# A change to a kernel

A Trainium2 kernel in Tile for eight cores. Each change is traced through the code before it is run; then its result is given, and at the end why.

## The inputs

From the reference program:

~~~python
D_MODEL = 2048
BATCH = 1
SEQ = 256
DEPTH = 2
CHUNK = 64
N_MIXERS = 2
N_GDN_LAYERS = (DEPTH + 1) // 2
N_S5_LAYERS = DEPTH // 2
GDN_K_HEADS = 16
GDN_V_HEADS = 32
GDN_HEAD_K = 128
GDN_HEAD_V = 128
GDN_CONV = 4
GDN_KEY_DIM = GDN_K_HEADS * GDN_HEAD_K
GDN_VAL_DIM = GDN_V_HEADS * GDN_HEAD_V
GDN_CONV_DIM = 2 * GDN_KEY_DIM + GDN_VAL_DIM
GDN_PROJ_DIM = GDN_CONV_DIM + GDN_VAL_DIM + 2 * GDN_V_HEADS
S5_GROUP_CH = 16
S5_GROUPS = D_MODEL // S5_GROUP_CH
S5_STATE = 64
FF_DIM = 4 * D_MODEL
PLE_DIM = 256
NORM_EPS = 1e-6
L2_EPS = 1e-6
kernel_name = 'hybrid_gdn_s5_stream_encoder'
~~~

## The kernel

This version passes the check below. Parts that the changes do not touch are left out, as marked.

~~~python
import math
import concourse.bass as bass
from concourse import mybir
AF = mybir.ActivationFunctionType
ALU = mybir.AluOpType
BF = mybir.dt.bfloat16
F32 = mybir.dt.float32
I32 = mybir.dt.int32
PSUM = bass.MemoryType.PSUM
G8 = [list(range(8))]
MESH = ("core_a", "core_b", "hbm")
P = 128
D = 2048
EPS = 1e-6
# ... lines 15 to 36 left out
def bc(ap, axis, n):
    a = ap.unsqueeze(axis)
    shape = list(a.shape)
    shape[axis] = n
    return a.to_broadcast(shape)
def kernel(tc, ins, outs):
    nc = tc.nc
    V, A, T, PL, SY = nc.vector, nc.scalar, nc.tensor, nc.gpsimd, nc.sync
    out = outs[0]
    pid = SY.partition_id()
    pa = A.partition_id()
    from contextlib import ExitStack
    with ExitStack() as es:
        cp = es.enter_context(tc.tile_pool(name="const", bufs=1))
        wp = es.enter_context(tc.tile_pool(name="wts", bufs=1))
        ges = ExitStack()
        banks = {"m": ges.enter_context(tc.tile_pool(name="pm", bufs=3, space=PSUM)),
                 "g": ges.enter_context(tc.tile_pool(name="pg", bufs=5, space=PSUM))}
        def mmbank(h=None):
            p = banks["m"] if h is None else banks["m"][h]
            return p.tile([P, 512], F32, name="mmb", tag="mm")
        def gbank(dtype=F32, h=None):
            p = banks["g"] if h is None else banks["g"][h]
            return p.tile([P, 512 if dtype == F32 else 1024], dtype, name="gb", tag="g")
        ap_ = ges.enter_context(tc.tile_pool(name="gdn", bufs=1))
        pools = {"tmp": ges.enter_context(tc.tile_pool(name="gtmp", bufs=2))}
        def tmp(shape, dtype, tag, bufs=None):
            return pools["tmp"].tile(shape, dtype, name=tag, tag=tag, bufs=bufs)
        def ftmp(shape, nm):
            return tmp(shape, F32, "f", 3) if math.prod(shape) > 128 * 256 else tmp(shape, F32, "e", 4)
        wba_all = ap_.tile([P, 16, 64], BF, name="wba_all")
        cdiag = ap_.tile([P, 32, P], BF, name="cdiag")
        pre = ap_.tile([P, 8, 260], BF, name="pre")
        bb = ap_.tile([P, 2, 16, 16], F32, name="bb")
        Cc = ap_.tile([P, 2, 16, 16], F32, name="Cc")
        brow = ap_.tile([P, 2, 16, 16], BF, name="brow")
        crw = ap_.tile([P, 2, 2, 2, 64], BF, name="crw")
        lamr = ap_.tile([16, 2, 2, 64], BF, name="lamr")
        lsb = ap_.tile([P, 16], BF, name="lsb")
        ALs = ap_.tile([P, 2, 4, 4, P], BF, name="ALs")
# ... lines 77 to 80 left out
        wkq = wp.tile([P, 8320], BF, name="wkq", tag="w01")
        w_in = [wkq[:, 0:4096].rearrange("p (k c) -> p k c", k=16), wkq[:, 4096:8192].rearrange("p (k c) -> p k c", k=16)]
        for i in range(2, 6):
            wv = wp.tile([P, 16, 256], BF, name=f"wv{i}", tag=f"w{i}")
            w_in.append(wv[:])
        wsrc = ins["gdn_w_in"][0].rearrange("(k p) c -> p k c", p=P)
        SY.dma_start(out=w_in[0], in_=wsrc[:, :, bass.ds(pid * 256 + 2048, 256)])
        SY.dma_start(out=w_in[1], in_=wsrc[:, :, bass.ds(pid * 256, 256)])
        SY.dma_start(out=wba_all[:], in_=wsrc[:, :, 12288:12352])
        for i in range(2):
            SY.dma_start(out=w_in[2 + i],
                         in_=wsrc[:, :, bass.ds(pid * 512 + 4096 + i * 256, 256)])
        for i in range(2):
            SY.dma_start(out=w_in[4 + i],
# ... lines 95 to 106 stand in the diff
        for i, nm in enumerate(("s5_lam_re", "s5_lam_im")):
# ... lines 108 to 113 stand in the diff
        PL.affine_select(out=identf[:], in_=identf[:], pattern=[[-1, P]], compare_op=ALU.not_equal,
                         fill=1.0, base=0, channel_multiplier=1)
        ident = cp.tile([P, P], BF, name="ident")
        V.tensor_copy(ident[:], identf[:])
        ones = cp.tile([P, P], BF, name="ones")
        V.memset(ones[:], 1.0)
        onesf = ap_.tile([P, P], F32, name="onesf")
        V.memset(onesf[:], 1.0)
        Uf = cp.tile([P, P], F32, name="Uf")
        PL.affine_select(out=Uf[:], in_=onesf[:], pattern=[[1, P]], compare_op=ALU.is_ge,
                         fill=0.0, base=0, channel_multiplier=-1)
        lowc = ap_.tile([P, P], BF, name="lowc")
        PL.affine_select(out=lowc[:], in_=ones[:], pattern=[[-1, P]], compare_op=ALU.is_ge,
                         fill=0.0, base=0, channel_multiplier=1)
        lows = ap_.tile([P, P], BF, name="lows")
        PL.affine_select(out=lows[:], in_=ones[:], pattern=[[-1, P]], compare_op=ALU.is_gt,
                         fill=0.0, base=0, channel_multiplier=1)
        def blockmask(dst, bs, src):
            nb = P // bs
            PL.affine_select(out=dst, in_=src, pattern=[[-bs, nb], [0, bs]], compare_op=ALU.is_ge,
                             fill=0.0, base=0, channel_multiplier=1)
            PL.affine_select(out=dst, in_=dst, pattern=[[bs, nb], [0, bs]], compare_op=ALU.is_ge,
                             fill=0.0, base=bs - 1, channel_multiplier=-1)
        msk = ap_.tile([P, 4, P], BF, name="msk")
        for i, bs in enumerate((16, 32, 64)):
            blockmask(msk[:, i, :], bs, lows[:])
        mL = ap_.tile([P, 4, P], BF, name="mL")
        V.tensor_copy(mL[:, 0, :], msk[:, 0, :])
        V.tensor_tensor(out=mL[:, 1, :], in0=msk[:, 1, :], in1=msk[:, 0, :], op=ALU.subtract)
        V.tensor_tensor(out=mL[:, 2, :], in0=msk[:, 2, :], in1=msk[:, 1, :], op=ALU.subtract)
# ... lines 144 to 154 stand in the diff
        g_fin = cst2[:, 8:10]
        d_col = cst2[:, 10:12]
        g_mix1 = cst2[:, 12:14]
        def rsqrt(dst, src, n, tag):
            y = tmp([P, n], F32, tag + "y", 3)
            V.tensor_scalar(out=y[:].bitcast(I32), in0=src.bitcast(I32), scalar1=-0.5,
                            scalar2=float(0x5F3759DF), op0=ALU.mult, op1=ALU.add)
            xh = tmp([P, n], F32, tag + "x")
            V.tensor_scalar(out=xh[:], in0=src, scalar1=-0.5, scalar2=None, op0=ALU.mult)
            for it in range(3):
                a = tmp([P, n], F32, tag + "a")
                V.tensor_tensor(out=a[:], in0=y[:], in1=y[:], op=ALU.mult)
                V.tensor_tensor(out=a[:], in0=a[:], in1=xh[:], op=ALU.mult)
                y2 = dst if it == 2 else tmp([P, n], F32, tag + "y", 3)[:]
                V.scalar_tensor_tensor(out=y2, in0=a[:], scalar=1.5, in1=y[:], op0=ALU.add, op1=ALU.mult)
                if it < 2:
                    class _Y:
                        def __init__(s, v): s.v = v
                        def __getitem__(s, k): return s.v
                    y = _Y(y2)
        def rowb(col, ps_slice):
            T.matmul(ps_slice, lhsT=col.to_broadcast([P, P]), rhs=identf[:], start=True, stop=True)
        xT = wp.tile([P, 16, 256], BF, name="xT", tag="oB1")
        for h in range(2):
            for q in range(2):
                pt = gbank(BF)
                for k in range(8):
                    T.transpose(pt[:, k * P:(k + 1) * P], xs[:, h, (q * 8 + k) * P:(q * 8 + k + 1) * P], ident[:])
                V.tensor_tensor(out=xT[:, q * 8:(q + 1) * 8, h * P:(h + 1) * P],
                                in0=pt[:].rearrange("p (k t) -> p k t", k=8),
                                in1=bc(g_mix0[:, q * 8:(q + 1) * 8], 2, P), op=ALU.mult)
        xss = ap_.tile([P, 2, 2], F32, name="xss")
        for h in range(2):
            for q in range(2):
                junk = tmp([P, 1024], BF, "t2k", 4)
                A.activation(junk[:], xs[:, h, q * 1024:(q + 1) * 1024], AF.Square, accum_out=xss[:, h, q:q + 1])
        xms = ap_.tile([P, 2], F32, name="xms")
        V.tensor_tensor(out=xms[:], in0=xss[:, :, 0], in1=xss[:, :, 1], op=ALU.add)
        V.tensor_scalar(out=xms[:], in0=xms[:], scalar1=1.0 / D, scalar2=EPS, op0=ALU.mult, op1=ALU.add)
        r0 = ap_.tile([P, 2], F32, name="r0")
        rsqrt(r0[:], xms[:], 2, "r0")
        r0row = ap_.tile([P, 256], F32, name="r0row")
        pr = gbank()
# ... lines 198 to 488 stand in the diff
        def s5t(shape, nm, dtype=F32):
            return ap_.tile(shape, dtype, name=nm)
        lam = s5t([P, 2, 16], "lam")
        pl_ = gbank(BF)
        for i in range(2):
            T.transpose(pl_[:, i * 16:(i + 1) * 16], lamr[:, i, :, :].rearrange("p a b -> p (a b)"), ident[0:16, 0:16])
        V.tensor_copy(lam[:].rearrange("p a b -> p (a b)"), pl_[:, 0:32])
        lre, lim = lam[:, 0, :], lam[:, 1, :]
        stp = s5t([P, 16], "stp")
        A.activation(stp[:], lsb[:], AF.Exp)
        ar = s5t([P, 16], "ar")
        ai = s5t([P, 16], "ai")
        V.tensor_tensor(out=ar[:], in0=lre, in1=stp[:], op=ALU.mult)
        V.tensor_tensor(out=ai[:], in0=lim, in1=stp[:], op=ALU.mult)
# ... lines 503 to 508 left out
        V.tensor_scalar(out=kk_[:], in0=ai[:], scalar1=1.0 / (2 * math.pi), scalar2=MAGIC, op0=ALU.mult, op1=ALU.add)
        V.tensor_scalar(out=kk_[:], in0=kk_[:], scalar1=-MAGIC, scalar2=None, op0=ALU.add)
        red = s5t([P, 16], "red")
        V.scalar_tensor_tensor(out=red[:], in0=kk_[:], scalar=-6.28125, in1=ai[:], op0=ALU.mult, op1=ALU.add)
        V.scalar_tensor_tensor(out=red[:], in0=kk_[:], scalar=-(2 * math.pi - 6.28125), in1=red[:], op0=ALU.mult,
                               op1=ALU.add)
        V.tensor_scalar(out=red[:], in0=red[:], scalar1=-3.1415925, scalar2=3.1415925, op0=ALU.max, op1=ALU.min)
# ... lines 516 to 519 left out
        V.tensor_tensor(out=sh[:], in0=sh[:], in1=sh[:], op=ALU.mult)
        V.tensor_scalar(out=u1[:, 0, :], in0=sh[:], scalar1=-2.0, scalar2=1.0, op0=ALU.mult, op1=ALU.add)
# ... lines 522 to 543 left out
        V.tensor_tensor(out=den[:], in0=lre, in1=lre, op=ALU.mult)
        V.tensor_tensor(out=t_[:], in0=lim, in1=lim, op=ALU.mult)
        V.tensor_tensor(out=den[:], in0=den[:], in1=t_[:], op=ALU.add)
        V.reciprocal(den[:], den[:])
        il = s5t([P, 2, 16], "il")
        V.tensor_tensor(out=il[:, 0, :], in0=lre, in1=den[:], op=ALU.mult)
        V.scalar_tensor_tensor(out=il[:, 1, :], in0=lim, scalar=-1.0, in1=den[:], op0=ALU.mult, op1=ALU.mult)
        nre = s5t([P, 16], "nre")
        V.tensor_scalar(out=nre[:], in0=L[:, 0, :, 1], scalar1=-1.0, scalar2=None, op0=ALU.add)
# ... lines 553 to 580 left out
        cmul(u2[:, 0, :], u2[:, 1, :], (u1[:, 0, :], u1[:, 1, :]), (u1[:, 0, :], u1[:, 1, :]), [P, 16], PL, "u2")
        cmul(u4[:, 0, 0, :], u4[:, 1, 0, :], (u2[:, 0, :], u2[:, 1, :]), (u2[:, 0, :], u2[:, 1, :]), [P, 16], PL, "u4")
        PL.memset(cosT[:, :, 0:1], 1.0)
        PL.memset(sinT[:, :, 0:1], 0.0)
        for k in range(6):
            n = 1 << k
            ub = (bc(u4[:, 0, k, :], 2, n), bc(u4[:, 1, k, :], 2, n))
            cmul(cosT[:, :, n:2 * n], sinT[:, :, n:2 * n], (cosT[:, :, 0:n], sinT[:, :, 0:n]), ub, [P, 16, n], PL,
                 f"ph{k}")
            if k < 5:
                cmul(u4[:, 0, k + 1, :], u4[:, 1, k + 1, :], (u4[:, 0, k, :], u4[:, 1, k, :]),
# ... lines 592 to 597 stand in the diff
        hT = []
        pt = gbank(BF)
        for h in range(2):
            for j in range(2):
                T.transpose(pt[:, (h * 2 + j) * P:(h * 2 + j + 1) * P], xsl[:, h, j * P:(j + 1) * P], ident[:])
        for h in range(2):
            t = cp.tile([P, 2, P], F32, name=f"hT{h}", tag=f"hT{h}", bufs=2)
            V.tensor_copy(t[:], pt[:, h * 256:(h + 1) * 256].rearrange("p (j t) -> p j t", j=2))
            hT.append(t)
        for h in range(2):
            S = st[h]
            pv_ = gbank(BF)
            for hd in range(4):
# ... lines 611 to 616 left out
        def gdn_out(h, pO):
            sq = tmp([P, 4, P], BF, "sq")
# ... lines 619 to 646 left out
        for kh in range(2):
# ... lines 648 to 650 left out
        for hd in range(4):
# ... lines 652 to 657 left out
        for hd in range(4):
# ... lines 659 to 664 left out
        def sumsq(h, pl):
            sq = tmp([P, 2, P], BF, f"q{h}", 4)
# ... lines 667 to 672 left out
        def send_h(h, g):
            pl = tmp([P, 258], BF, f"q{h}", 4)
# ... lines 675 to 699 left out
        def stage_wout(h):
            ps = mmbank(h)
# ... lines 702 to 708 left out
        def stage_mlp(h, rc, up, dn):
            act = ap_.tile([P, 8, P], BF, name=f"act{h}", tag=f"act{h}")
            for grp in range(2):
                ps = mmbank(h)
# ... lines 713 to 725 left out
            for dg in range(4):
                ps = mmbank(h)
# ... lines 728 to 736 left out
        def stage_red(h, rs, r2row):
            ps = mmbank(h)
# ... lines 739 to 746 left out
        def prep_ple(l, pw, pl):
            pt = gbank(BF, 0)
# ... lines 749 to 753 left out
            ps = mmbank(0)
# ... lines 755 to 761 left out
        def stage_gate(h, rc, gw, pp):
            rr = norm_row(h, rc)
            ps = mmbank(h)
# ... lines 765 to 779 left out
        lp = es.enter_context(tc.tile_pool(name="late", bufs=1, reuse_waits="tile"))
        ap_ = lp
        pools["tmp"] = es.enter_context(tc.tile_pool(name="ltmp", bufs=2, reuse_waits="tile"))
# ... lines 783 to 789 left out
        SY.dma_start(out=s5wi[:], in_=ins["s5_w_in"][0].rearrange("(k p) c -> p k c", p=P))
# ... lines 791 to 795 left out
        def stage_s5(h, rc):
            rr = norm_row(h, rc)
            ps = mmbank(h)
# ... lines 799 to 807 left out
            for j in range(2):
                for g in range(8):
                    c0 = (j * 8 + g) * 32
# ... lines 811 to 857 left out
            pl = tmp([P, 256], BF, f"q{h}", 4)
# ... lines 859 to 862 left out
        def stage_s5out(h, rg):
            ps = mmbank(h)
# ... lines 865 to 912 left out
        PL.affine_select(out=mask8[:], in_=ones[:, 0:8], pattern=[[-16, 8]], compare_op=ALU.is_ge, fill=0.0, base=0,
                         channel_multiplier=1)
        PL.affine_select(out=mask8[:], in_=mask8[:], pattern=[[16, 8]], compare_op=ALU.is_ge, fill=0.0, base=15,
                         channel_multiplier=-1)
# ... lines 917 to 937 left out
        PL.affine_select(out=Jm[:], in_=Jm[:], pattern=[[-1, P]], compare_op=ALU.not_equal, fill=1.0, base=-64,
                         channel_multiplier=1)
        PL.affine_select(out=Jm[:], in_=Jm[:], pattern=[[-1, P]], compare_op=ALU.not_equal, fill=-1.0, base=64,
                         channel_multiplier=1)
# ... lines 942 to 964 left out
~~~

## The check

Each version is built for the chip and then run in the instruction-level simulator with its race detector on. The run must end, and the outputs must be finite and agree with the reference within bounds. A version can fail by a data race, a semaphore race, a deadlock, NaN or inf, wrong values, a read of memory that it has not written, or a refusal by the build. The simulator fills memory that was never written with NaN and refuses most reads of bytes that still belong to an earlier tile. Tile gives a tile its slot at its first write; tiles of one tag take their slots in the order in which the code first writes them, while other ready work may be reordered; a deadlock over slots is found when the kernel is built.

## Change 1, to the kernel above

~~~diff
--- before.py
+++ after.py
@@ -95,12 +95,13 @@
                          in_=wsrc[:, :, bass.ds(pid * 512 + 8192 + i * 256, 256)])
         xsl = ap_.tile([P, 2, 256], BF, name="xsl")
         crow = ap_.tile([64, P], BF, name="crow")
-        A.dma_start(out=crow[0:16, :], in_=ins["norm_mix"][0].rearrange("(k p) -> k p", p=P))
+        crow0 = ap_.tile([16, P], BF, name="crow0")
+        A.dma_start(out=crow0[:], in_=ins["norm_mix"][0].rearrange("(k p) -> k p", p=P))
         conv = ins["gdn_conv_w"][0]
-        for r0_, J, base, mul in ((17, 2, 2048, 256), (25, 2, 0, 256), (33, 4, 4096, 512)):
-            for j in range(J):
-                A.dma_start(out=crow[r0_ + 4 * j:r0_ + 4 * j + 4, :], in_=conv[:, bass.ds(pa * mul + base + j * P, P)])
-        A.dma_start(out=crow[16:17, :], in_=ins["gdn_o_norm"][:, :])
+        crowc = ap_.tile([4, 1024], BF, name="crowc")
+        for c0, J, base, mul in ((0, 2, 2048, 256), (256, 2, 0, 256), (512, 4, 4096, 512)):
+            A.dma_start(out=crowc[:, c0:c0 + J * P], in_=conv[:, bass.ds(pa * mul + base, J * P)])
+        A.dma_start(out=crow[0:1, :], in_=ins["gdn_o_norm"][:, :])
         alog = cp.tile([P, 2, 4], BF, name="alog")
         A.dma_start(out=alog[:, 0, :], in_=ins["gdn_a_log"][0].partition_broadcast(P))
         A.dma_start(out=alog[:, 1, :], in_=ins["gdn_dt_bias"][0].partition_broadcast(P))
@@ -108,6 +109,12 @@
             for u in range(2):
                 PL.dma_start(out=lamr[:, i, u, :], in_=ins[nm][0])
         PL.dma_start(out=lsb[:], in_=ins["s5_log_step"][0].partition_broadcast(P))
+        for i, nm in enumerate(("s5_b_re", "s5_b_im")):
+            for u in range(2):
+                PL.dma_start(out=brow[u * 64:(u + 1) * 64, i, :, :], in_=ins[nm][0].rearrange("g p c -> p g c"))
+        for i, nm in enumerate(("s5_c_re", "s5_c_im")):
+            for u in range(2):
+                PL.dma_start(out=crw[:, i, :, u, :], in_=ins[nm][0].rearrange("(j g) c p -> (g c) j p", j=2))
         crow2 = ap_.tile([16, P], BF, name="crow2")
         identf = cp.tile([P, P], F32, name="identf")
         PL.memset(identf[:], 0.0)
@@ -144,11 +151,11 @@
         V.tensor_tensor(out=mL[:, 3, :], in0=lows[:], in1=msk[:, 2, :], op=ALU.subtract)
         cst = cp.tile([P, 64], F32, name="cst")
         pst = gbank(BF)
-        T.transpose(pst[:, 0:49], crow[0:49, :], ident[0:49, 0:49])
-        V.tensor_copy(cst[:, 0:49], pst[:, 0:49])
+        T.transpose(pst[:, 0:16], crow0[:], ident[0:16, 0:16])
+        V.tensor_copy(cst[:, 0:16], pst[:, 0:16])
         g_mix0 = cst[:, 0:16]
-        o_col = cst[:, 16:17]
-        cvw = cst[:, 17:49]
+        cvw = cst[:, 16:48]
+        o_col = cst[:, 48:49]
         cst2 = cp.tile([P, 14], F32, name="cst2")
         g_mlp = [cst2[:, 0:2], cst2[:, 2:4]]
         g_ple = [cst2[:, 4:6], cst2[:, 6:8]]
@@ -198,291 +205,15 @@
         for h in range(2):
             rowb(r0[:, h:h + 1], pr[:, h * P:(h + 1) * P])
         V.tensor_copy(r0row[:], pr[:, 0:256])
-        for i in range(16):
-            V.tensor_scalar(out=cdiag[:, i, :], in0=ident[:], scalar1=cvw[:, i:i + 1], scalar2=None, op0=ALU.mult)
-        for i in range(16, 32):
-            PL.tensor_scalar(out=cdiag[:, i, :], in0=ident[:], scalar1=cvw[:, i:i + 1], scalar2=None, op0=ALU.mult)
-        V.memset(pre[:, :, 0:4], 0.0)
-        qkv = ap_.tile([P, 8, 256], BF, name="qkv")
-        zs = ap_.tile([P, 4, 256], BF, name="zs")
-        def proj(pair, ps):
-            for t in range(2):
-                for k in range(16):
-                    T.matmul(ps[:, t * 256:(t + 1) * 256], lhsT=w_in[pair][:, k, t * P:(t + 1) * P], rhs=xT[:, k, :],
-                             start=(k == 0), stop=(k == 15))
-        r0b = bc(r0row[:], 1, 2)
-        def project(pair):
-            ps = mmbank()
-            proj(pair, ps)
-            ps3 = ps[:].rearrange("p (t n) -> p t n", t=2)
-            if pair < 4:
-                V.tensor_tensor(out=pre[:, pair * 2:pair * 2 + 2, 4:260], in0=ps3, in1=r0b, op=ALU.mult)
-                pc = mmbank()
-                for t in range(2):
-                    ti = pair * 2 + t
-                    for tap in range(4):
-                        T.matmul(pc[:, t * 256:(t + 1) * 256], lhsT=cdiag[:, ti * 4 + tap, :],
-                                 rhs=pre[:, ti, 1 + tap:257 + tap], start=(tap == 0), stop=(tap == 3))
-                th = tmp([P, 512], F32, "t2k", 4)
-                A.activation(th[:], pc[:], AF.Tanh, scale=0.5)
-                V.scalar_tensor_tensor(out=qkv[:, pair * 2:pair * 2 + 2, :].rearrange("p a b -> p (a b)"),
-                                       in0=th[:], scalar=1.0, in1=pc[:], op0=ALU.add, op1=ALU.mult)
-            else:
-                zr = tmp([P, 512], F32, "t2k", 4)
-                V.tensor_tensor(out=zr[:].rearrange("p (t n) -> p t n", t=2), in0=ps3, in1=r0b, op=ALU.mult)
-                th = tmp([P, 512], F32, "t2k", 4)
-                A.activation(th[:], zr[:], AF.Tanh, scale=0.5)
-                zt = tmp([P, 512], F32, "t2k", 4)
-                V.scalar_tensor_tensor(out=zt[:], in0=th[:], scalar=1.0, in1=zr[:], op0=ALU.add, op1=ALU.mult)
-                V.tensor_scalar(out=zs[:, (pair - 4) * 2:(pair - 4) * 2 + 2, :].rearrange("p a b -> p (a b)"),
-                                in0=zt[:], scalar1=o_col[:, 0:1], scalar2=0.5, op0=ALU.mult, op1=ALU.mult)
-        for pair in range(2):
-            project(pair)
-        wba = ap_.tile([P, 16, 8], BF, name="wba")
-        pv = V.partition_id()
-        V.tensor_copy(wba[:, :, 0:4], wba_all[:, :, bass.ds(pv * 4, 4)])
-        V.tensor_copy(wba[:, :, 4:8], wba_all[:, :, bass.ds(pv * 4 + 32, 4)])
-        pba = gbank()
-        for h in range(2):
-            for k in range(16):
-                T.matmul(pba[:, h * 8:(h + 1) * 8], lhsT=xT[:, k, h * P:(h + 1) * P], rhs=wba[:, k, :],
-                         start=(k == 0), stop=(k == 15))
-        ba = ap_.tile([P, 2, 8], F32, name="ba")
-        for h in range(2):
-            V.tensor_scalar(out=ba[:, h, :], in0=pba[:, h * 8:(h + 1) * 8], scalar1=r0[:, h:h + 1], scalar2=None,
-                            op0=ALU.mult)
-        beta = ap_.tile([P, 2, 4], F32, name="beta")
-        A.activation(beta[:], ba[:, :, 0:4], AF.Tanh, scale=0.5)
-        V.tensor_scalar(out=beta[:], in0=beta[:], scalar1=0.5, scalar2=0.5, op0=ALU.mult, op1=ALU.add)
-        nbeta = ap_.tile([P, 2, 4], F32, name="nbeta")
-        V.tensor_scalar(out=nbeta[:], in0=beta[:], scalar1=-1.0, scalar2=None, op0=ALU.mult)
-        hbeta = ap_.tile([P, 2, 4], F32, name="hbeta")
-        V.tensor_scalar(out=hbeta[:], in0=beta[:], scalar1=0.5, scalar2=None, op0=ALU.mult)
-        gg = ap_.tile([P, 2, 4], F32, name="gg")
-        sa = ap_.tile([P, 2, 4], F32, name="sa")
-        sb_ = ap_.tile([P, 2, 4], F32, name="sb_")
-        V.tensor_tensor(out=sa[:], in0=ba[:, :, 4:8], in1=bc(alog[:, 1, :], 1, 2), op=ALU.add)
-        V.tensor_scalar(out=sb_[:], in0=sa[:], scalar1=-1.0, scalar2=None, op0=ALU.mult)
-        V.tensor_tensor(out=sb_[:], in0=sb_[:], in1=sa[:], op=ALU.min)
-        ea = ap_.tile([P, 4], F32, name="ea")
-        A.activation(ea[:], alog[:, 0, :], AF.Exp)
-        A.activation(sb_[:], sb_[:], AF.Exp)
-        A.activation(sb_[:], sb_[:], AF.Ln, bias=1.0)
-        V.scalar_tensor_tensor(out=sa[:], in0=sa[:], scalar=0.0, in1=sb_[:], op0=ALU.max, op1=ALU.add)
-        V.scalar_tensor_tensor(out=gg[:], in0=sa[:], scalar=-1.0, in1=bc(ea[:], 1, 2), op0=ALU.mult, op1=ALU.mult)
-        def allgather(o, i, h):
-            with tc.collective(replica_groups=G8, shared_outs=[o], sems=1, stream=f"s{h}") as cc:
-                (recv,) = cc.sems
-                inc = cc.remote_dma_broadcast_einops(o, i, remote_sem=recv, repeat="R p f -> S p R f")
-                cc.wait_inc(recv, inc, acquire=[o])
-        def alltoall(o, i, h):
-            with tc.collective(replica_groups=G8, shared_outs=[o], sems=1, stream=f"s{h}") as cc:
-                (recv,) = cc.sems
-                inc = cc.remote_dma_broadcast_einops(o, i, remote_sem=recv, rearrange="R p S f -> S p R f")
-                cc.wait_inc(recv, inc, acquire=[o])
-        kq = qkv[:, 0:4, :]
-        rkq = ap_.tile([P, 2, 4], F32, name="rkq")
-        pss = gbank()
-        for h in range(2):
-            sq = tmp([P, 4, P], BF, "sq")
-            A.activation(sq[:], kq[:, :, h * P:(h + 1) * P], AF.Square, scale=0.5)
-            for t in range(4):
-                T.matmul(pss[:, h * 4 + t:h * 4 + t + 1], lhsT=sq[:, t, :], rhs=ones[:, 0:1], start=True, stop=True)
-        sse = ap_.tile([P, 8], F32, name="sse")
-        V.tensor_scalar(out=sse[:], in0=pss[:, 0:8], scalar1=EPS, scalar2=None, op0=ALU.add)
-        rsqrt(rkq[:].rearrange("p a b -> p (a b)"), sse[:], 8, "rk")
-        V.tensor_scalar(out=rkq[:, :, 0:2], in0=rkq[:, :, 0:2], scalar1=0.5, scalar2=None, op0=ALU.mult)
-        V.tensor_scalar(out=rkq[:, :, 2:4], in0=rkq[:, :, 2:4], scalar1=0.5 * 128 ** -0.5, scalar2=None, op0=ALU.mult)
-        pgc = gbank()
-        for h in range(2):
-            T.matmul(pgc[:, h * 4:h * 4 + 4], lhsT=Uf[:], rhs=gg[:, h, :], start=True, stop=True)
-        gc = ap_.tile([P, 2, 4], F32, name="gc")
-        V.tensor_copy(gc[:].rearrange("p a b -> p (a b)"), pgc[:, 0:8])
-        nbeg = ap_.tile([P, 4], F32, name="nbeg")
-        A.activation(nbeg[:], gc[:, 1, :], AF.Exp)
-        V.tensor_tensor(out=nbeg[:], in0=nbeg[:], in1=nbeta[:, 1, :], op=ALU.mult)
-        st = [dict(), dict()]
-        for h in range(2):
-            S = st[h]
-            tsl = slice(h * P, (h + 1) * P)
-            prr = gbank()
-            for t in range(4):
-                rowb(rkq[:, h, t:t + 1], prr[:, t * P:(t + 1) * P])
-            kqn = ap_.tile([P, 4, P], BF, name=f"kqn{h}")
-            V.tensor_tensor(out=kqn[:], in0=prr[:].rearrange("p (t n) -> p t n", t=4), in1=kq[:, :, tsl], op=ALU.mult)
-            S["kqn"] = kqn
-            pR = gbank()
-            for hd in range(4):
-                T.matmul(pR[:, hd * P:(hd + 1) * P], lhsT=gg[:, h, hd:hd + 1].to_broadcast([P, P]), rhs=Uf[:],
-                         start=True, stop=True)
-            dec = tmp([P, 4, P], F32, "t2k", 4)
-            for hd in range(4):
-                V.tensor_scalar(out=dec[:, hd, :], in0=pR[:, hd * P:(hd + 1) * P], scalar1=gc[:, h, hd:hd + 1],
-                                scalar2=0.0, op0=ALU.subtract, op1=ALU.max)
-            if h == 1:
-                egr = ap_.tile([P, 4, P], BF, name="egr")
-                A.activation(egr[:], pR[:].rearrange("p (a b) -> p a b", a=4), AF.Exp)
-            else:
-                dl = ap_.tile([P, 4], F32, name="dl")
-                V.tensor_tensor(out=dl[:], in0=pR[:, 127:512:128], in1=gc[:, 0, :], op=ALU.subtract)
-                A.activation(dl[:], dl[:], AF.Exp)
-            decb = tmp([P, 4, P], BF, "decb")
-            A.activation(decb[:], dec[:], AF.Exp, scale=-1.0)
-            pkk = gbank()
-            for kh in range(2):
-                T.matmul(pkk[:, kh * P:(kh + 1) * P], lhsT=kqn[:, kh, :], rhs=kqn[:, kh, :], start=True, stop=True)
-            for kh in range(2):
-                T.matmul(pkk[:, (2 + kh) * P:(3 + kh) * P], lhsT=kqn[:, 2 + kh, :], rhs=kqn[:, kh, :],
-                         start=True, stop=True)
-            An = tmp([P, 4, P], BF, "An")
-            for hd in range(4):
-                V.scalar_tensor_tensor(out=An[:, hd, :], in0=pkk[:, (hd // 2) * P:(hd // 2 + 1) * P],
-                                       scalar=nbeta[:, h, hd:hd + 1], in1=decb[:, hd, :], op0=ALU.mult, op1=ALU.mult)
-            QK = tmp([P, 4, P], BF, "QK")
-            for kh in range(2):
-                V.tensor_tensor(out=QK[:, 2 * kh:2 * kh + 2, :],
-                                in0=bc(pkk[:, (2 + kh) * P:(3 + kh) * P], 1, 2),
-                                in1=decb[:, 2 * kh:2 * kh + 2, :], op=ALU.mult)
-            PL.tensor_tensor(out=QK[:], in0=QK[:], in1=bc(lowc[:], 1, 4), op=ALU.mult)
-            lev = []
-            for i in range(4):
-                AL = ALs[:, h, i, :, :]
-                eng = PL if i >= 2 else V
-                eng.tensor_tensor(out=AL, in0=An[:], in1=bc(mL[:, i, :], 1, 4), op=ALU.mult)
-                lev.append(AL)
-            S["lev"] = lev
-            pq = gbank(BF)
-            for hd in range(4):
-                T.transpose(pq[:, hd * P:(hd + 1) * P], QK[:, hd, :], ident[:])
-            QKT = ap_.tile([P, 4, P], BF, name=f"QKT{h}")
-            A.activation(QKT[:].rearrange("p a b -> p (a b)"), pq[:, 0:512], AF.Copy)
-            S["QKT"] = QKT
-            Mt = lev[0]
-            pt = gbank(BF)
-            for hd in range(4):
-                T.transpose(pt[:, hd * P:(hd + 1) * P], Mt[:, hd, :], ident[:])
-            M1 = ap_.tile([P, 4, P], BF, name=f"M1_{h}")
-            A.activation(M1[:].rearrange("p a b -> p (a b)"), pt[:, 0:512], AF.Copy)
-            S["M"], S["Mt"] = M1, Mt
-            if h == 0:
-                pkt = gbank(BF)
-                for kh in range(2):
-                    T.transpose(pkt[:, kh * P:(kh + 1) * P], kqn[:, kh, :], ident[:])
-                kd = ap_.tile([P, 4, P], BF, name="kd")
-                for hd in range(4):
-                    V.tensor_scalar(out=kd[:, hd, :], in0=pkt[:, (hd // 2) * P:(hd // 2 + 1) * P],
-                                    scalar1=dl[:, hd:hd + 1], scalar2=None, op0=ALU.mult)
-            else:
-                qg = ap_.tile([P, 4, P], BF, name="qg")
-                for kh in range(2):
-                    V.tensor_tensor(out=qg[:, 2 * kh:2 * kh + 2, :], in0=bc(kqn[:, 2 + kh, :], 1, 2),
-                                    in1=egr[:, 2 * kh:2 * kh + 2, :], op=ALU.mult)
-        def mm4(lhs, rhs, both=None):
-            ps = gbank()
-            for hd in range(4):
-                T.matmul(ps[:, hd * P:(hd + 1) * P], lhsT=lhs[:, hd, :], rhs=rhs[:, hd, :], start=True, stop=True)
-            return ps[:].rearrange("p (a b) -> p a b", a=4)
-        identb = bc(ident[:], 1, 4)
-        scr = wp.tile([P, 8320], BF, name="scr", tag="w01")
-        scr_n = [0]
-        def newt(nm):
-            if scr_n[0] < 16:
-                scr_n[0] += 1
-                o = (scr_n[0] - 1) * 512
-                return scr[:, o:o + 512].rearrange("p (a b) -> p a b", a=4)
-            return tmp([P, 4, P], BF, "nw", 10)
-        for h in range(2):
-            S = st[h]
-            IM = newt("IM"); V.tensor_tensor(out=IM[:], in0=S["M"][:], in1=identb, op=ALU.add)
-            S["IM"] = IM
-        for h in range(2):
-            S = st[h]
-            p1 = mm4(S["Mt"], S["M"])
-            M2 = newt("M2"); V.tensor_copy(M2[:], p1)
-            p2 = mm4(S["M"], S["Mt"])
-            M2t = newt("M2t"); A.activation(M2t[:], p2, AF.Copy)
-            I2t = newt("I2t"); V.tensor_tensor(out=I2t[:], in0=M2t[:], in1=identb, op=ALU.add)
-            S["M2"], S["M2t"], S["I2t"] = M2, M2t, I2t
-        for h in range(2):
-            S = st[h]
-            p2 = mm4(S["M2"], S["M2t"])
-            M4t = newt("M4t"); A.activation(M4t[:], p2, AF.Copy)
-            p1 = mm4(S["M2t"], S["M2"])
-            M4 = newt("M4"); A.activation(M4[:], p1, AF.Copy)
-            I4t = newt("I4t"); V.tensor_tensor(out=I4t[:], in0=M4t[:], in1=identb, op=ALU.add)
-            py = mm4(S["I2t"], S["IM"])
-            Y1 = newt("Y1"); A.activation(Y1[:], py, AF.Copy)
-            S["M4"], S["M4t"], S["I4t"], S["Y1"] = M4, M4t, I4t, Y1
-        for h in range(2):
-            S = st[h]
-            p2 = mm4(S["M4"], S["M4t"])
-            I8t = newt("I8t"); V.tensor_tensor(out=I8t[:], in0=p2, in1=identb, op=ALU.add)
-            py = mm4(S["I4t"], S["Y1"])
-            Y2 = newt("Y2"); A.activation(Y2[:], py, AF.Copy)
-            S["I8t"], S["Y2"] = I8t, Y2
-        for h in range(2):
-            S = st[h]
-            p1 = mm4(S["I8t"], S["Y2"])
-            X = newt("X0"); A.activation(X[:], p1, AF.Copy)
-            p2 = mm4(S["Y2"], S["I8t"])
-            Xt = newt("Xt0"); A.activation(Xt[:], p2, AF.Copy)
-            S["X"], S["Xt"] = X, Xt
-        for lv in range(1, 4):
-            for h in range(2):
-                S = st[h]
-                pw_ = mm4(S["lev"][lv], S["X"])
-                W = newt("W"); A.activation(W[:], pw_, AF.Copy)
-                S["W"] = W
-            for h in range(2):
-                S = st[h]
-                p1 = mm4(S["Xt"], S["W"])
-                X = newt(f"X{lv}"); V.tensor_tensor(out=X[:], in0=p1, in1=S["X"][:], op=ALU.add)
-                if lv < 3:
-                    p2 = mm4(S["W"], S["Xt"])
-                    Xt = newt(f"Xt{lv}")
-                    V.tensor_tensor(out=Xt[:], in0=p2, in1=S["Xt"][:], op=ALU.add)
-                    S["Xt"] = Xt
-                S["X"] = X
-        for pair in range(2, 6):
-            project(pair)
-        w_out = wp.tile([P, 32, 256], BF, name="w_out", tag="wO")
-        osrc = ins["gdn_w_out"][0].rearrange("(k p) c -> p k c", p=P)
-        for i in range(2):
-            SY.dma_start(out=w_out[:, i * 16:(i + 1) * 16, :], in_=osrc[:, i * 16:(i + 1) * 16, :])
-        def load_mlp(l):
-            up = [wp.tile([P, 16, 256], BF, name=f"up{l}_{q}", tag=f"w{2 + q}") for q in range(4)]
-            us = ins["mlp_w_up"][l].rearrange("(k p) c -> p k c", p=P)
-            for q in range(4):
-                SY.dma_start(out=up[q][:], in_=us[:, :, q * 256:(q + 1) * 256])
-            return up
-        def load_down(l):
-            dn = [lp.tile([P, 8, 512], BF, name=f"dn{l}_{q}", tag=f"wD{q}") for q in range(4)]
-            ds_ = ins["mlp_w_down"][l].rearrange("(k p) c -> p k c", p=P)
-            for q in range(4):
-                SY.dma_start(out=dn[q][:], in_=ds_[:, :, q * 512:(q + 1) * 512])
-            return dn
-        def load_gate(l):
-            gw = lp.tile([P, 16, 256], BF, name=f"gw{l}", tag="wG")
-            SY.dma_start(out=gw[:], in_=ins["ple_w_gate"][l].rearrange("(k p) c -> p k c", p=P))
-            pw = lp.tile([P, 2, 256], BF, name=f"pw{l}", tag="wP")
-            SY.dma_start(out=pw[:], in_=ins["ple_w_proj"][l].rearrange("(k p) c -> p k c", p=P))
-            pl = lp.tile([P, 2, 256], BF, name=f"pl{l}", tag="pP")
-            SY.dma_start(out=pl[:], in_=ins["p"][l][0].rearrange("(h p) d -> p h d", p=P))
-            return gw, pw, pl
-        up0 = load_mlp(0)
-        for i, nm in enumerate(("s5_b_re", "s5_b_im")):
-            for u in range(2):
-                A.dma_start(out=brow[u * 64:(u + 1) * 64, i, :, :], in_=ins[nm][0].rearrange("g p c -> p g c"))
-        for i, nm in enumerate(("s5_c_re", "s5_c_im")):
-            for u in range(2):
-                A.dma_start(out=crw[:, i, :, u, :], in_=ins[nm][0].rearrange("(j g) c p -> (g c) j p", j=2))
-        A.dma_start(out=xsl[:], in_=ins["x"][0].rearrange("(h p) d -> p h d", p=P)[:, :, bass.ds(pa * 256, 256)])
-        A.dma_start(out=crow2[0:4, :], in_=ins["norm_mlp"].rearrange("l (j p) -> (l j) p", p=P))
-        A.dma_start(out=crow2[4:8, :], in_=ins["norm_ple"].rearrange("l (j p) -> (l j) p", p=P))
-        A.dma_start(out=crow2[8:10, :], in_=ins["norm_final"].rearrange("(j p) -> j p", p=P))
-        A.dma_start(out=crow2[10:12, :], in_=ins["s5_d"].rearrange("l (j p) -> (l j) p", p=P))
-        A.dma_start(out=crow2[12:14, :],
-                    in_=ins["norm_mix"][1, bass.ds(pa * 256, 256)].rearrange("(j p) -> j p", p=P))
+        pst2 = gbank(BF)
+        for i in range(8):
+            T.transpose(pst2[:, 4 * i:4 * i + 4], crowc[:, i * P:(i + 1) * P], ident[0:4, 0:4])
+        T.transpose(pst2[:, 32:33], crow[0:1, :], ident[0:1, 0:1])
+        V.tensor_copy(cst[:, 16:49], pst2[:, 0:33])
+        for i in range(32):
+            col = i
+            (V if i < 16 else PL).tensor_scalar(out=cdiag[:, i, :], in0=ident[:], scalar1=cvw[:, col:col + 1],
+                                                scalar2=None, op0=ALU.mult)
         cosT = cp.tile([P, 16, 64], F32, name="cosT")
         sinT = cp.tile([P, 16, 64], F32, name="sinT")
         rhoT = cp.tile([P, 16, 32], F32, name="rhoT")
@@ -592,6 +323,281 @@
                      (u4[:, 0, k, :], u4[:, 1, k, :]), [P, 16], PL, f"u4{k}")
         V.tensor_copy(rhoT[:], bc(rho[:], 2, 32))
         V.memset(rhoT[:, :, 0:1], 0.0)
+        V.memset(pre[:, :, 0:4], 0.0)
+        qkv = ap_.tile([P, 8, 256], BF, name="qkv")
+        zs = ap_.tile([P, 4, 256], BF, name="zs")
+        def proj(pair, ps):
+            for t in range(2):
+                for k in range(16):
+                    T.matmul(ps[:, t * 256:(t + 1) * 256], lhsT=w_in[pair][:, k, t * P:(t + 1) * P], rhs=xT[:, k, :],
+                             start=(k == 0), stop=(k == 15))
+        r0b = bc(r0row[:], 1, 2)
+        def project(pair):
+            ps = mmbank()
+            proj(pair, ps)
+            ps3 = ps[:].rearrange("p (t n) -> p t n", t=2)
+            if pair < 4:
+                V.tensor_tensor(out=pre[:, pair * 2:pair * 2 + 2, 4:260], in0=ps3, in1=r0b, op=ALU.mult)
+                pc = mmbank()
+                for t in range(2):
+                    ti = pair * 2 + t
+                    for tap in range(4):
+                        T.matmul(pc[:, t * 256:(t + 1) * 256], lhsT=cdiag[:, ti * 4 + tap, :],
+                                 rhs=pre[:, ti, 1 + tap:257 + tap], start=(tap == 0), stop=(tap == 3))
+                th = tmp([P, 512], F32, "t2k", 4)
+                A.activation(th[:], pc[:], AF.Tanh, scale=0.5)
+                V.scalar_tensor_tensor(out=qkv[:, pair * 2:pair * 2 + 2, :].rearrange("p a b -> p (a b)"),
+                                       in0=th[:], scalar=1.0, in1=pc[:], op0=ALU.add, op1=ALU.mult)
+            else:
+                zr = tmp([P, 512], F32, "t2k", 4)
+                V.tensor_tensor(out=zr[:].rearrange("p (t n) -> p t n", t=2), in0=ps3, in1=r0b, op=ALU.mult)
+                th = tmp([P, 512], F32, "t2k", 4)
+                A.activation(th[:], zr[:], AF.Tanh, scale=0.5)
+                zt = tmp([P, 512], F32, "t2k", 4)
+                V.scalar_tensor_tensor(out=zt[:], in0=th[:], scalar=1.0, in1=zr[:], op0=ALU.add, op1=ALU.mult)
+                V.tensor_scalar(out=zs[:, (pair - 4) * 2:(pair - 4) * 2 + 2, :].rearrange("p a b -> p (a b)"),
+                                in0=zt[:], scalar1=o_col[:, 0:1], scalar2=0.5, op0=ALU.mult, op1=ALU.mult)
+        for pair in range(2):
+            project(pair)
+        wba = ap_.tile([P, 16, 8], BF, name="wba")
+        pv = V.partition_id()
+        V.tensor_copy(wba[:, :, 0:4], wba_all[:, :, bass.ds(pv * 4, 4)])
+        V.tensor_copy(wba[:, :, 4:8], wba_all[:, :, bass.ds(pv * 4 + 32, 4)])
+        pba = gbank()
+        for h in range(2):
+            for k in range(16):
+                T.matmul(pba[:, h * 8:(h + 1) * 8], lhsT=xT[:, k, h * P:(h + 1) * P], rhs=wba[:, k, :],
+                         start=(k == 0), stop=(k == 15))
+        ba = ap_.tile([P, 2, 8], F32, name="ba")
+        for h in range(2):
+            V.tensor_scalar(out=ba[:, h, :], in0=pba[:, h * 8:(h + 1) * 8], scalar1=r0[:, h:h + 1], scalar2=None,
+                            op0=ALU.mult)
+        beta = ap_.tile([P, 2, 4], F32, name="beta")
+        A.activation(beta[:], ba[:, :, 0:4], AF.Tanh, scale=0.5)
+        V.tensor_scalar(out=beta[:], in0=beta[:], scalar1=0.5, scalar2=0.5, op0=ALU.mult, op1=ALU.add)
+        nbeta = ap_.tile([P, 2, 4], F32, name="nbeta")
+        V.tensor_scalar(out=nbeta[:], in0=beta[:], scalar1=-1.0, scalar2=None, op0=ALU.mult)
+        hbeta = ap_.tile([P, 2, 4], F32, name="hbeta")
+        V.tensor_scalar(out=hbeta[:], in0=beta[:], scalar1=0.5, scalar2=None, op0=ALU.mult)
+        gg = ap_.tile([P, 2, 4], F32, name="gg")
+        sa = ap_.tile([P, 2, 4], F32, name="sa")
+        sb_ = ap_.tile([P, 2, 4], F32, name="sb_")
+        V.tensor_tensor(out=sa[:], in0=ba[:, :, 4:8], in1=bc(alog[:, 1, :], 1, 2), op=ALU.add)
+        V.tensor_scalar(out=sb_[:], in0=sa[:], scalar1=-1.0, scalar2=None, op0=ALU.mult)
+        V.tensor_tensor(out=sb_[:], in0=sb_[:], in1=sa[:], op=ALU.min)
+        ea = ap_.tile([P, 4], F32, name="ea")
+        A.activation(ea[:], alog[:, 0, :], AF.Exp)
+        A.activation(sb_[:], sb_[:], AF.Exp)
+        A.activation(sb_[:], sb_[:], AF.Ln, bias=1.0)
+        V.scalar_tensor_tensor(out=sa[:], in0=sa[:], scalar=0.0, in1=sb_[:], op0=ALU.max, op1=ALU.add)
+        V.scalar_tensor_tensor(out=gg[:], in0=sa[:], scalar=-1.0, in1=bc(ea[:], 1, 2), op0=ALU.mult, op1=ALU.mult)
+        def allgather(o, i, h):
+            with tc.collective(replica_groups=G8, shared_outs=[o], sems=1, stream=f"s{h}") as cc:
+                (recv,) = cc.sems
+                inc = cc.remote_dma_broadcast_einops(o, i, remote_sem=recv, repeat="R p f -> S p R f")
+                cc.wait_inc(recv, inc, acquire=[o])
+        def alltoall(o, i, h):
+            with tc.collective(replica_groups=G8, shared_outs=[o], sems=1, stream=f"s{h}") as cc:
+                (recv,) = cc.sems
+                inc = cc.remote_dma_broadcast_einops(o, i, remote_sem=recv, rearrange="R p S f -> S p R f")
+                cc.wait_inc(recv, inc, acquire=[o])
+        kq = qkv[:, 0:4, :]
+        rkq = ap_.tile([P, 2, 4], F32, name="rkq")
+        pss = gbank()
+        for h in range(2):
+            sq = tmp([P, 4, P], BF, "sq")
+            A.activation(sq[:], kq[:, :, h * P:(h + 1) * P], AF.Square, scale=0.5)
+            for t in range(4):
+                T.matmul(pss[:, h * 4 + t:h * 4 + t + 1], lhsT=sq[:, t, :], rhs=ones[:, 0:1], start=True, stop=True)
+        sse = ap_.tile([P, 8], F32, name="sse")
+        V.tensor_scalar(out=sse[:], in0=pss[:, 0:8], scalar1=EPS, scalar2=None, op0=ALU.add)
+        rsqrt(rkq[:].rearrange("p a b -> p (a b)"), sse[:], 8, "rk")
+        V.tensor_scalar(out=rkq[:, :, 0:2], in0=rkq[:, :, 0:2], scalar1=0.5, scalar2=None, op0=ALU.mult)
+        V.tensor_scalar(out=rkq[:, :, 2:4], in0=rkq[:, :, 2:4], scalar1=0.5 * 128 ** -0.5, scalar2=None, op0=ALU.mult)
+        pgc = gbank()
+        for h in range(2):
+            T.matmul(pgc[:, h * 4:h * 4 + 4], lhsT=Uf[:], rhs=gg[:, h, :], start=True, stop=True)
+        gc = ap_.tile([P, 2, 4], F32, name="gc")
+        V.tensor_copy(gc[:].rearrange("p a b -> p (a b)"), pgc[:, 0:8])
+        nbeg = ap_.tile([P, 4], F32, name="nbeg")
+        A.activation(nbeg[:], gc[:, 1, :], AF.Exp)
+        V.tensor_tensor(out=nbeg[:], in0=nbeg[:], in1=nbeta[:, 1, :], op=ALU.mult)
+        st = [dict(), dict()]
+        for h in range(2):
+            S = st[h]
+            tsl = slice(h * P, (h + 1) * P)
+            prr = gbank()
+            for t in range(4):
+                rowb(rkq[:, h, t:t + 1], prr[:, t * P:(t + 1) * P])
+            kqn = ap_.tile([P, 4, P], BF, name=f"kqn{h}")
+            V.tensor_tensor(out=kqn[:], in0=prr[:].rearrange("p (t n) -> p t n", t=4), in1=kq[:, :, tsl], op=ALU.mult)
+            S["kqn"] = kqn
+            pR = gbank()
+            for hd in range(4):
+                T.matmul(pR[:, hd * P:(hd + 1) * P], lhsT=gg[:, h, hd:hd + 1].to_broadcast([P, P]), rhs=Uf[:],
+                         start=True, stop=True)
+            dec = tmp([P, 4, P], F32, "t2k", 4)
+            for hd in range(4):
+                V.tensor_scalar(out=dec[:, hd, :], in0=pR[:, hd * P:(hd + 1) * P], scalar1=gc[:, h, hd:hd + 1],
+                                scalar2=0.0, op0=ALU.subtract, op1=ALU.max)
+            if h == 1:
+                egr = ap_.tile([P, 4, P], BF, name="egr")
+                A.activation(egr[:], pR[:].rearrange("p (a b) -> p a b", a=4), AF.Exp)
+            else:
+                dl = ap_.tile([P, 4], F32, name="dl")
+                V.tensor_tensor(out=dl[:], in0=pR[:, 127:512:128], in1=gc[:, 0, :], op=ALU.subtract)
+                A.activation(dl[:], dl[:], AF.Exp)
+            decb = tmp([P, 4, P], BF, "decb")
+            A.activation(decb[:], dec[:], AF.Exp, scale=-1.0)
+            pkk = gbank()
+            for kh in range(2):
+                T.matmul(pkk[:, kh * P:(kh + 1) * P], lhsT=kqn[:, kh, :], rhs=kqn[:, kh, :], start=True, stop=True)
+            for kh in range(2):
+                T.matmul(pkk[:, (2 + kh) * P:(3 + kh) * P], lhsT=kqn[:, 2 + kh, :], rhs=kqn[:, kh, :],
+                         start=True, stop=True)
+            An = tmp([P, 4, P], BF, "An")
+            for hd in range(4):
+                V.scalar_tensor_tensor(out=An[:, hd, :], in0=pkk[:, (hd // 2) * P:(hd // 2 + 1) * P],
+                                       scalar=nbeta[:, h, hd:hd + 1], in1=decb[:, hd, :], op0=ALU.mult, op1=ALU.mult)
+            QK = tmp([P, 4, P], BF, "QK")
+            for kh in range(2):
+                V.tensor_tensor(out=QK[:, 2 * kh:2 * kh + 2, :],
+                                in0=bc(pkk[:, (2 + kh) * P:(3 + kh) * P], 1, 2),
+                                in1=decb[:, 2 * kh:2 * kh + 2, :], op=ALU.mult)
+            PL.tensor_tensor(out=QK[:], in0=QK[:], in1=bc(lowc[:], 1, 4), op=ALU.mult)
+            lev = []
+            for i in range(4):
+                AL = ALs[:, h, i, :, :]
+                eng = PL if i >= 2 else V
+                eng.tensor_tensor(out=AL, in0=An[:], in1=bc(mL[:, i, :], 1, 4), op=ALU.mult)
+                lev.append(AL)
+            S["lev"] = lev
+            pq = gbank(BF)
+            for hd in range(4):
+                T.transpose(pq[:, hd * P:(hd + 1) * P], QK[:, hd, :], ident[:])
+            QKT = ap_.tile([P, 4, P], BF, name=f"QKT{h}")
+            A.activation(QKT[:].rearrange("p a b -> p (a b)"), pq[:, 0:512], AF.Copy)
+            S["QKT"] = QKT
+            Mt = lev[0]
+            pt = gbank(BF)
+            for hd in range(4):
+                T.transpose(pt[:, hd * P:(hd + 1) * P], Mt[:, hd, :], ident[:])
+            M1 = ap_.tile([P, 4, P], BF, name=f"M1_{h}")
+            A.activation(M1[:].rearrange("p a b -> p (a b)"), pt[:, 0:512], AF.Copy)
+            S["M"], S["Mt"] = M1, Mt
+            if h == 0:
+                pkt = gbank(BF)
+                for kh in range(2):
+                    T.transpose(pkt[:, kh * P:(kh + 1) * P], kqn[:, kh, :], ident[:])
+                kd = ap_.tile([P, 4, P], BF, name="kd")
+                for hd in range(4):
+                    V.tensor_scalar(out=kd[:, hd, :], in0=pkt[:, (hd // 2) * P:(hd // 2 + 1) * P],
+                                    scalar1=dl[:, hd:hd + 1], scalar2=None, op0=ALU.mult)
+            else:
+                qg = ap_.tile([P, 4, P], BF, name="qg")
+                for kh in range(2):
+                    V.tensor_tensor(out=qg[:, 2 * kh:2 * kh + 2, :], in0=bc(kqn[:, 2 + kh, :], 1, 2),
+                                    in1=egr[:, 2 * kh:2 * kh + 2, :], op=ALU.mult)
+        def mm4(lhs, rhs, both=None):
+            ps = gbank()
+            for hd in range(4):
+                T.matmul(ps[:, hd * P:(hd + 1) * P], lhsT=lhs[:, hd, :], rhs=rhs[:, hd, :], start=True, stop=True)
+            return ps[:].rearrange("p (a b) -> p a b", a=4)
+        identb = bc(ident[:], 1, 4)
+        scr = wp.tile([P, 8320], BF, name="scr", tag="w01")
+        scr_n = [0]
+        def newt(nm):
+            if scr_n[0] < 16:
+                scr_n[0] += 1
+                o = (scr_n[0] - 1) * 512
+                return scr[:, o:o + 512].rearrange("p (a b) -> p a b", a=4)
+            return tmp([P, 4, P], BF, "nw", 10)
+        for h in range(2):
+            S = st[h]
+            IM = newt("IM"); V.tensor_tensor(out=IM[:], in0=S["M"][:], in1=identb, op=ALU.add)
+            S["IM"] = IM
+        for h in range(2):
+            S = st[h]
+            p1 = mm4(S["Mt"], S["M"])
+            M2 = newt("M2"); V.tensor_copy(M2[:], p1)
+            p2 = mm4(S["M"], S["Mt"])
+            M2t = newt("M2t"); A.activation(M2t[:], p2, AF.Copy)
+            I2t = newt("I2t"); V.tensor_tensor(out=I2t[:], in0=M2t[:], in1=identb, op=ALU.add)
+            S["M2"], S["M2t"], S["I2t"] = M2, M2t, I2t
+        for h in range(2):
+            S = st[h]
+            p2 = mm4(S["M2"], S["M2t"])
+            M4t = newt("M4t"); A.activation(M4t[:], p2, AF.Copy)
+            p1 = mm4(S["M2t"], S["M2"])
+            M4 = newt("M4"); A.activation(M4[:], p1, AF.Copy)
+            I4t = newt("I4t"); V.tensor_tensor(out=I4t[:], in0=M4t[:], in1=identb, op=ALU.add)
+            py = mm4(S["I2t"], S["IM"])
+            Y1 = newt("Y1"); A.activation(Y1[:], py, AF.Copy)
+            S["M4"], S["M4t"], S["I4t"], S["Y1"] = M4, M4t, I4t, Y1
+        for h in range(2):
+            S = st[h]
+            p2 = mm4(S["M4"], S["M4t"])
+            I8t = newt("I8t"); V.tensor_tensor(out=I8t[:], in0=p2, in1=identb, op=ALU.add)
+            py = mm4(S["I4t"], S["Y1"])
+            Y2 = newt("Y2"); A.activation(Y2[:], py, AF.Copy)
+            S["I8t"], S["Y2"] = I8t, Y2
+        for h in range(2):
+            S = st[h]
+            p1 = mm4(S["I8t"], S["Y2"])
+            X = newt("X0"); A.activation(X[:], p1, AF.Copy)
+            p2 = mm4(S["Y2"], S["I8t"])
+            Xt = newt("Xt0"); A.activation(Xt[:], p2, AF.Copy)
+            S["X"], S["Xt"] = X, Xt
+        for lv in range(1, 4):
+            for h in range(2):
+                S = st[h]
+                pw_ = mm4(S["lev"][lv], S["X"])
+                W = newt("W"); A.activation(W[:], pw_, AF.Copy)
+                S["W"] = W
+            for h in range(2):
+                S = st[h]
+                p1 = mm4(S["Xt"], S["W"])
+                X = newt(f"X{lv}"); V.tensor_tensor(out=X[:], in0=p1, in1=S["X"][:], op=ALU.add)
+                if lv < 3:
+                    p2 = mm4(S["W"], S["Xt"])
+                    Xt = newt(f"Xt{lv}")
+                    V.tensor_tensor(out=Xt[:], in0=p2, in1=S["Xt"][:], op=ALU.add)
+                    S["Xt"] = Xt
+                S["X"] = X
+        for pair in range(2, 6):
+            project(pair)
+        w_out = wp.tile([P, 32, 256], BF, name="w_out", tag="wO")
+        osrc = ins["gdn_w_out"][0].rearrange("(k p) c -> p k c", p=P)
+        for i in range(2):
+            SY.dma_start(out=w_out[:, i * 16:(i + 1) * 16, :], in_=osrc[:, i * 16:(i + 1) * 16, :])
+        def load_mlp(l):
+            up = [wp.tile([P, 16, 256], BF, name=f"up{l}_{q}", tag=f"w{2 + q}") for q in range(4)]
+            us = ins["mlp_w_up"][l].rearrange("(k p) c -> p k c", p=P)
+            for q in range(4):
+                SY.dma_start(out=up[q][:], in_=us[:, :, q * 256:(q + 1) * 256])
+            return up
+        def load_down(l):
+            dn = [lp.tile([P, 8, 512], BF, name=f"dn{l}_{q}", tag=f"wD{q}") for q in range(4)]
+            ds_ = ins["mlp_w_down"][l].rearrange("(k p) c -> p k c", p=P)
+            for q in range(4):
+                SY.dma_start(out=dn[q][:], in_=ds_[:, :, q * 512:(q + 1) * 512])
+            return dn
+        def load_gate(l):
+            gw = lp.tile([P, 16, 256], BF, name=f"gw{l}", tag="wG")
+            SY.dma_start(out=gw[:], in_=ins["ple_w_gate"][l].rearrange("(k p) c -> p k c", p=P))
+            pw = lp.tile([P, 2, 256], BF, name=f"pw{l}", tag="wP")
+            SY.dma_start(out=pw[:], in_=ins["ple_w_proj"][l].rearrange("(k p) c -> p k c", p=P))
+            pl = lp.tile([P, 2, 256], BF, name=f"pl{l}", tag="pP")
+            SY.dma_start(out=pl[:], in_=ins["p"][l][0].rearrange("(h p) d -> p h d", p=P))
+            return gw, pw, pl
+        SY.dma_start(out=xsl[:], in_=ins["x"][0].rearrange("(h p) d -> p h d", p=P)[:, :, bass.ds(pid * 256, 256)])
+        SY.dma_start(out=crow2[0:4, :], in_=ins["norm_mlp"].rearrange("l (j p) -> (l j) p", p=P))
+        SY.dma_start(out=crow2[4:8, :], in_=ins["norm_ple"].rearrange("l (j p) -> (l j) p", p=P))
+        SY.dma_start(out=crow2[8:10, :], in_=ins["norm_final"].rearrange("(j p) -> j p", p=P))
+        SY.dma_start(out=crow2[10:12, :], in_=ins["s5_d"].rearrange("l (j p) -> (l j) p", p=P))
+        SY.dma_start(out=crow2[12:14, :],
+                    in_=ins["norm_mix"][1, bass.ds(pid * 256, 256)].rearrange("(j p) -> j p", p=P))
+        up0 = load_mlp(0)
         pc2 = gbank(BF)
         T.transpose(pc2[:, 0:14], crow2[0:14, :], ident[0:14, 0:14])
         V.tensor_copy(cst2[:], pc2[:, 0:14])
~~~

### Trace

**Step 1. Hunks in order.**
- Hunk 1: `norm_mix` moves from `crow[0:16, :]` to a new tile `crow0` [16,128]. The conv taps move from 4-row strips of `crow` to a new tile `crowc` [4,1024]. `gdn_o_norm` goes to `crow[0:1, :]`.
- Hunk 2: the `brow` and `crw` loads move from the ACT queue, late, to the Pool queue, early.
- Hunk 3: the transpose of 49 rows becomes one of 16. `cvw` becomes `cst[:, 16:48]` and `o_col` becomes `cst[:, 48:49]`.
- Hunk 4: the GDN block leaves this place. A new bank `pst2` takes eight 4-row transposes and one 1-row transpose, then one copy fills `cst[:, 16:49]`. The `cdiag` loops merge into one.
- Hunk 5: the GDN block returns after the S5 constants. The `xsl` and `crow2` loads go to SP with `pid`, ahead of `load_mlp(0)`.

**Step 2. Do the conv taps land in the columns that `cdiag` reads?**
Old: row `r0_ + 4*j + tap`, so rows 17..24, 25..32 and 33..48, and `cvw` began at column 17. Hence `cvw` column 4*ti+tap held tap `tap` of tile ti, with tiles 0,1 from base 2048, 2,3 from base 0, and 4..7 from base 4096.
New: `(0, 2, 2048, 256), (256, 2, 0, 256), (512, 4, 4096, 512)`.
- c0=0 fills columns 0:256, which are tiles 0,1.
- c0=256 fills 256:512, tiles 2,3.
- c0=512 fills 512:1024, tiles 4..7.

Together these cover all 1024 columns of the four partitions. The last core reads 7·512+4096 = 7680 to 8192, the exact end of `GDN_CONV_DIM` = 2·2048+4096 = 8192.

Transpose i takes `crowc[:, i*P:(i+1)*P]` [4,128] to `pst2[:, 4*i:4*i+4]`: i=0 gives columns 0..3, i=3 gives 12..15, i=7 gives 28..31. The copy `V.tensor_copy(cst[:, 16:49], pst2[:, 0:33])` puts column 4i+tap at cst 16+4i+tap, which is `cvw` column 4i+tap. The reader `lhsT=cdiag[:, ti * 4 + tap, :]` finds the same tap as before.

**Step 3. Are the narrow bf16 transposes safe in PSUM?**
The Trainium skill's PSUM page says that a 2-byte transpose writes two slots as one 4-byte word and zeroes the slot after an odd count. The 4-wide outputs start at byte 8i, so every pair is an aligned word. The 1-wide output sits at slot 32, byte 64, aligned, and zeroes slot 33. Could that zero hurt? The copy stops at `pst2[:, 0:33]`, so slot 33 is never read, and all of slots 0..32 are written before the copy.
The page also says that such a transpose clears the bank's bits and never accumulates. Nine into one bank therefore leave one another's data alone, since only bits are cleared and the columns are disjoint.
Operands: `crowc[:, ...]` with `ident[0:4, 0:4]`, and `crow[0:1, :]` with `ident[0:1, 0:1]`, all start at partition 0. For [1,128] against [1,1] the output is [128,1]. Shapes agree.

**Step 4. Who writes `cst` and its views before the reads?**
`cst[:, 0:16]` comes from `pst[:, 0:16]`, and `g_mix0` reads only those. `cst[:, 16:49]` is written just ahead of the `cdiag` loop. `o_col` = column 48 receives `pst2` column 32, the o_norm transpose, and is read in `project` for pairs 4 and 5, later in the code. `crow[0:1, :]` is filled by `in_=ins["gdn_o_norm"][:, :]`, the same [1,128] source as before. Rows 1..63 of `crow` are unwritten, and no printed line reads them now.
In the merged loop, `(V if i < 16 else PL)` with `col = i` gives the old split: 0..15 on VectorE, 16..31 on GpSimd, all operands in SBUF. No PSUM operand reaches GpSimd.

**Step 5. The S5 block now runs before the GDN block. Does it need anything from GDN?**
Printed lines read `lamr`, `lsb`, `ident`, `gbank`, `ap_`, all made earlier. Bodies at 503-508, 516-519, 522-543 and 553-580 are left out, so their full reads cannot be confirmed. `cst2` is still filled after both blocks by `V.tensor_copy(cst2[:], pc2[:, 0:14])`, and in the passing order that also stood after the S5 block, so S5 never read a filled `cst2` there.

Could a Python name be overwritten by the reversed order? GDN assigns `sa`, `sb_`, `ea`, `gc`, `st`, `S`, `pt`, `X`, `W`. The printed S5 names include `lam`, `lre`, `lim`, `stp`, `ar`, `ai`, `red`, `il`, `nre`, `u1`, `u2`, `u4`, `rho`. No pair of these meets. `pt` is reassigned before its next use by `pt = gbank(BF)`.

**Step 6. `brow` and `crw` on the Pool queue.**
Shapes are unchanged: 64 partitions by 16 by 16, and 128 by 2 by 64. The same loads ran on ACT, whose queue cannot cast, so no cast is involved; the DMA page allows plain copies from either. The descriptor count per `brow` load is 64·16 = 1024 runs, 64 per engine over 16 engines, which is small. Both u halves and both i values are written, so all 128 partitions are filled. Any S5 reader stands later in the code, and Tile draws the read-after-write edge from tile accesses.

**Step 7. Slots and queues: can a cycle arise?**
`scr` (tag "w01") still follows `project(0)` and `project(1)`, the readers of `wkq`. The `up0` tiles (w2..w5) still follow `project(2..5)`. In the printed lines "t2k" keeps junk first, then pairs 0, 1. `pst2` takes a "g" slot, is read once by the copy, and is freed. The S5 bank `pl_` is freed by the `lam` copy. S5 depends on DMAs and constants only, so S5-before-GDN adds only forward edges.
On SP, `xsl` and `crow2` now come ahead of the `up` loads that wait for w2..w5. None of them waits on a GDN result, and the hT transposes and `pc2` read them later. That leaves no wait pointing backwards on SP.

**Step 8. The register behind `bass.ds(pid * 256, 256)`.**
`pid = SY.partition_id()` belongs to SP, and both moved dynamic loads are `SY.dma_start`. The conv loads stay on `A` with `pa`. Offsets: 7·256+256 = 2048, the end of D. `crow2` rows 0..13 are written by the same five ranges that the transpose reads (`crow2[0:14, :]`).

**Step 9. Space.**
Growth is 2048 bytes (`crowc`) plus 256 (`crow0`) per partition in the gdn pool. The total cannot be formed, because tiles in the left-out lines are unseen.

**Step 10. Weighing.**
Nothing printed fails. The riskiest new access is the 33-column read of `pst2`; it is closed by transposes that cover columns 0..32 exactly, with the 1-wide one last and its padding outside the read. The remaining risk is SBUF space from 2.3 KiB of growth, and unseen S5 lines that might use a GDN name. The forecast is a pass.

Verdict before the run: it passes the check (chance of passing: 83 in 100).

### Result

The version passed the check.

## Why change 1 passed

A near version read memory that it had not written, or went out of bounds:

~~~text
concourse.bass_interp.WorkerFailure: Worker process crashed during simulation: 1 (exit code 1), 2 (exit code 1), 3 (exit code 1), 4 (exit code 1), 5 (exit code 1), 6 (exit code 1), 7 (exit code 1), 8 (exit code 1)
Worker 1 raised ValueError: crow_142: access pattern [[256, 4], [1, 256]] at element offset 0, with 2-byte elements, spans bytes [0, 512) of each partition, counted from the tensor's first byte there, but the tensor's bytes there are [0, 256). On trn2 a run past the end does not wrap into the next partition: it lands on whatever is allocated after the tensor in the same one. Keep the access inside the tensor, or allocate one tensor that covers the whole range
[cut]
~~~

From that version to this one:

~~~diff
--- before.py
+++ after.py
@@ -99,8 +99,8 @@
         A.dma_start(out=crow0[:], in_=ins["norm_mix"][0].rearrange("(k p) -> k p", p=P))
         conv = ins["gdn_conv_w"][0]
-        for r0_, J, base, mul in ((0, 2, 2048, 256), (8, 2, 0, 256), (16, 4, 4096, 512)):
-            A.dma_start(out=crow[r0_:r0_ + 4 * J, :].rearrange("(t j) p -> t j p", t=4),
-                        in_=conv[:, bass.ds(pa * mul + base, J * P)].rearrange("t (j p) -> t j p", p=P))
-        A.dma_start(out=crow[32:33, :], in_=ins["gdn_o_norm"][:, :])
+        crowc = ap_.tile([4, 1024], BF, name="crowc")
+        for c0, J, base, mul in ((0, 2, 2048, 256), (256, 2, 0, 256), (512, 4, 4096, 512)):
+            A.dma_start(out=crowc[:, c0:c0 + J * P], in_=conv[:, bass.ds(pa * mul + base, J * P)])
+        A.dma_start(out=crow[0:1, :], in_=ins["gdn_o_norm"][:, :])
         alog = cp.tile([P, 2, 4], BF, name="alog")
         A.dma_start(out=alog[:, 0, :], in_=ins["gdn_a_log"][0].partition_broadcast(P))
@@ -207,9 +207,10 @@
         V.tensor_copy(r0row[:], pr[:, 0:256])
         pst2 = gbank(BF)
-        T.transpose(pst2[:, 0:33], crow[0:33, :], ident[0:33, 0:33])
+        for i in range(8):
+            T.transpose(pst2[:, 4 * i:4 * i + 4], crowc[:, i * P:(i + 1) * P], ident[0:4, 0:4])
+        T.transpose(pst2[:, 32:33], crow[0:1, :], ident[0:1, 0:1])
         V.tensor_copy(cst[:, 16:49], pst2[:, 0:33])
         for i in range(32):
-            ti, tap = i // 4, i % 4
-            col = tap * 2 + ti if ti < 2 else 8 + tap * 2 + ti - 2 if ti < 4 else 16 + tap * 4 + ti - 4
+            col = i
             (V if i < 16 else PL).tensor_scalar(out=cdiag[:, i, :], in0=ident[:], scalar1=cvw[:, col:col + 1],
                                                 scalar2=None, op0=ALU.mult)
~~~

The place most likely to break was the new route of the conv taps from DRAM into `cvw`. The passing version loads them with `A.dma_start(out=crowc[:, c0:c0 + J * P], ...)`: four partitions, one tap each, and J·128 contiguous elements inside a tile whose row is 1024 elements. The starts 0, 256 and 512 with widths 256, 256 and 512 fill the row exactly. Dim 0 alone picks the partition. Eight transposes of `crowc[:, i * P:(i + 1) * P]` then put tap t of tile i in `pst2` column 4i+t, so `col = i` is right.

The near version wrote `crow[r0_:r0_ + 4 * J, :].rearrange("(t j) p -> t j p", t=4)`, which asks a later dimension to step partitions. For J=2 the message shows `[[256, 4], [1, 256]]`: four partitions two rows apart, each running 256 elements, or 512 bytes, where a `crow` row holds 128 elements, 256 bytes. The rule is in the message and in the Trainium skill's DMA page: the partition comes from dim 0 only, and a run past the end of the row stays in the same partition. The `crowc` line removes that access.

On a chip. No chip run of this version is shown, and a pass in the simulator leaves that open.

The trace in hindsight. The forecast was right. Steps 2 and 3 decided it: the ranges 0:256, 256:512 and 512:1024 recount to 1024, the last core ends at 7·512+4096+512 = 8192, and `pst2` columns 0 to 32 are all written before the copy. Step 2 checked where the data land, yet did not name the partition rule that the near version broke. Step 5 rested partly on left-out S5 lines, step 9 on a total that cannot be formed; the pass settles both doubts, space and a clash of names, for the build and the simulator. Step 7's absence of a slot cycle is settled for the build too.

To carry over. When a load that fills several row strips of an SBUF tile is merged into one DMA, check that only dim 0 of the SBUF side steps partitions and that each run fits the tile's row; then recount the columns the transposes give to the readers.
